# A change to a kernel

A Trainium2 kernel in raw Bass. Each change is traced through the code before it is run; then its result is given, and at the end why.

## The inputs

From the reference program:

~~~python
D_MODEL = 1024
BATCH = 1
SEQ = 256
DEPTH = 1
RET_HEADS = 8
RET_HEAD_DIM = 64
RET_WIDTH = RET_HEADS * RET_HEAD_DIM
RET_CHUNK = 128
MLA_HEADS = 8
MLA_NOPE_DIM = 64
MLA_ROPE_DIM = 32
MLA_V_DIM = 64
MLA_Q_RANK = 256
MLA_KV_RANK = 128
MLA_WIDTH = MLA_HEADS * MLA_V_DIM
MIX_WIDTH = RET_WIDTH + MLA_WIDTH
IN_WIDTH = 4 * RET_WIDTH + MLA_Q_RANK + MLA_KV_RANK + MLA_ROPE_DIM
D_FF = 2816
CONV_WIDTH = 3
Q_BLOCK = 128
ROPE_BASE = 10000.0
EPS = 1e-6
DEPTH_2 = 2
GRID_W = 64
CTX_LEN = 256
LN_EPS = 1e-5
HEAD_DIM = 64
N_HEADS_A = D_MODEL // (2 * HEAD_DIM)
V_DIM = 2 * HEAD_DIM
QK_W = N_HEADS_A * 2 * HEAD_DIM
V_W = N_HEADS_A * V_DIM
ATTN_OUT = V_W
ATTN_SCALE = HEAD_DIM ** -0.5
ROPE_AXIS_PAIRS = HEAD_DIM // 4
CHUNK = 128
SGU_GROUPS = 4
SGU_W = D_MODEL // 2
SGU_GC = SGU_W // SGU_GROUPS
AB_IN = 2 * QK_W + V_W + 2 * SGU_W
AB_OUT = ATTN_OUT + SGU_W
AB_SPLITS = [QK_W, 2 * QK_W, 2 * QK_W + V_W, 2 * QK_W + V_W + SGU_W]
POOL_WINDOWS = (2, 4, 8, 16)
P_HEADS = 8
def setup_inputs(seed=0):
    out = dict(first_inputs(seed))
    for name, value in second_inputs(seed + 1).items():
        if name != "x":
            out[name + "_2"] = value
    return out
def setup_inputs(seed=0):
    import zlib
    import numpy as np
    out = dict(_drawn_inputs(seed))
    spreads = {}
    factors = {'ret_gn_w': 21.324,
     'mla_q_norm_w': 8.0,
     'mla_kv_norm_w': 7.782,
     'ffn_norm_w': 3.328,
     'conv_b': 14.672,
     'ada_b_2': 2.952,
     'diff_lam_2': 5.43,
     'diff_norm_g_2': 21.4,
     'sgu_ln_g_2': 23.136,
     'sgu_ln_b_2': 47.829,
     'sgu_b_2': 7.76,
     'pool_scale_2': 4.804}
    for name, (base, spread) in spreads.items():
        noise = np.random.default_rng([zlib.crc32(name.encode()), seed]).standard_normal(out[name].shape)
        drawn = base * np.exp(spread * noise) if base else spread * noise
        out[name] = __import__('jax').numpy.asarray(drawn.astype(out[name].dtype))
    for name, factor in factors.items():
        out[name] = (out[name] * factor).astype(out[name].dtype)
    return out
~~~

## The kernel

This version passes the check below. Parts that the changes do not touch are left out, as marked.

~~~python
import math
import numpy as np
import concourse.bass as bass
# ... lines 4 to 10 stand in the diff
ACT = mybir.ActivationFunctionType
AX = mybir.AxisListType.X
SLOTS = 4
SPLITS = 3
# ... lines 15 to 20 left out
TWO_PI = 2.0 * math.pi
C1 = 6.28125
C2 = float(np.float32(np.floor((TWO_PI - C1) * 2.0 ** 20) / 2.0 ** 20))
# ... lines 24 to 29 stand in the diff
    for name, n in (("attn", 8), ("gn", 4), ("qn", 2), ("kvn", 1), ("ffn", 8), ("cw", 132), ("cb", 44),
                    ("dng", 1), ("sgb", 4), ("ps", 8), ("c", 8), ("cc", 8), ("fn", 8),
                    ("lg", 24), ("lb", 24)):
# ... lines 33 to 37 left out
T_PEER = (141, 431)
T_PIN, T_PG, T_PO, T_END = 413, 421, 423, 703
STAGE = ([(T_IN, "in"), (T_UQ, "lat"), (T_WO, "wo"), (T_UP, "up"), (T_DN, "dn"), (T_AB, "ab"), (T_ABO, "abo"),
          (T_PEER[0], "peer0"), (T_PIN, "pool"), (T_PEER[1], "peer1")])
# ... lines 42 to 44 left out
    def mark(self, *events, by=1):
        self.n += by
        for e in events:
            self.when[e] = self.n
        return self.sem, by
    def at(self, event):
        return self.sem, self.when[event] if self.strict else self.when.get(event, 1)
    def now(self):
        return self.sem, max(self.n, 1)
class Tally:
# ... lines 55 to 58 left out
    memset = iota = affine_select = dma_start = indirect_dma_start = wait_ge = then_inc = _nothing
def ada_plan():
# ... lines 61 to 64 left out
    for stage, n, k in room:
        here = plan[(stage, n)] = []
        for _ in range(k):
            if due is not None:
# ... lines 69 to 75 left out
    assert step == 96 and due is None
    return plan
ADA_PLAN = ada_plan()
# ... lines 79 to 84 stand in the diff
    def __init__(self, nc, A, out):
        self.nc, self.A, self.out = nc, A, out
        self.lines = {}
# ... lines 88 to 90 left out
        self.ring = f("ring", [128, SLOTS, 1024])
        self.spl = f("spl", [128, SPLITS, 2, 1024], F32R)
        self.hT = f("hT", [128, 2, 8, 256], F32R)
        self.ident = f("ident", [128, 128])
        self.iot = f("iot", [128, 128])
        self.ones = f("ones", [128, 128])
        self.cols = f("cols", [128, 288])
# ... lines 98 to 105 stand in the diff
        a = self.overlay
        self.xr = a("xr", 0, [128, 2, 1024])
        self.aring = a("aring", 2048, [128, ASLOTS, 1024])
# ... lines 109 to 157 left out
        self.S = a("S", 0, [128, 128, 256])
# ... lines 159 to 164 left out
        self.idx = a("idx", 30976, [128, 16, 16])
        self.idu = a("idu", 31232, [128, 16, 16], U32)
        self.bv = a("bv", 31488, [128, 8, 16])
# ... lines 168 to 179 stand in the diff
        self.mR = a("mR", 20480, [128, 2, 8, 256], F32R)
        self.ln = {}
        for key, at in (("abo", 30720), ("peer0", 2048), ("pool", 13312), ("peer1", 2048)):
            self.ln[key] = [a(f"{n}_{key}", at + i * 1024, [128, w]) for i, (n, w) in
# ... lines 184 to 186 left out
        self.src = self.weight_tiles()
        self.smat = 0
# ... lines 189 to 197 left out
        self.lst, self.lag, self.lnb = s(24), s(4), s(2)
        self.zs = s(8)
        self.ld = [self.line(f"ring{i}_loaded") for i in range(SLOTS)]
# ... lines 201 to 207 stand in the diff
        self.ada_pe = self.line("ada_pe")
        self.ada_act = self.line("ada_act")
# ... lines 210 to 216 stand in the diff
    def overlay(self, name, word, shape, dt=F32):
        return self.nc.alloc_sbuf_tensor_at(name, shape, dt, offset=self.base + 4 * (self.arena + word))
# ... lines 219 to 225 stand in the diff
            self.lines[name] = Line(self.nc.alloc_semaphore(f"s_{name}"))
        return self.lines[name]
    def stage(self, name):
        return self.line(f"{name}_pe"), self.line(f"{name}_act"), self.line(f"{name}_dve")
    def begin(self):
# ... lines 231 to 236 stand in the diff
        return self.spl[:, n % SPLITS, 0, :], self.spl[:, n % SPLITS, 1, :]
    def wcol(self, name, i=0):
        return self.cols[:, COLS[name] + i:COLS[name] + i + 1]
    def cols8(self, name, i=0):
        return self.cols[:, COLS[name] + 8 * i:COLS[name] + 8 * i + 8]
    def weight_tiles(self):
        A = self.A
        src = [A["w_in"][n] for n in range(20)]
        src += [A["w_uq"][k * 128:(k + 1) * 128, :] for k in range(2)]
        src.append(A["w_ukv"])
        src += [A["w_out"][n] for n in range(8)]
        for f in range(22):
            src += [A["w_up"][f], A["w_up"][f + 22]]
        src += [A["w_down"][k * 128:(k + 1) * 128, :] for k in range(22)]
        src += [A["ab_in"][(n + 24) % 32] for n in range(32)]
        src += [A["ab_out"][n] for n in range(12)]
        for l in range(2):
            if l:
                src += [A["pool_in"][n] for n in range(8)]
                src += [A["pool_grp"][n] for n in range(2)]
                src += [A["pool_out"][n] for n in range(8)]
            src += [A["peer_wq"][l, n] for n in range(16)]
            src += [A["peer_u"][l, n] for n in range(128)]
            src += [A["peer_v"][l, n] for n in range(128)]
        assert len(src) == T_END
        return src
# ... lines 263 to 272 left out
def pe_fold(q, P, slot):
    b = P.ps[7]
    for kind, i in ADA_PLAN[slot]:
        if kind != "fold":
            continue
# ... lines 278 to 292 left out
                q.matmul(b[:, 7:8], P.acc[:, z, 896:1024], P.ones[:, 0:1], start=True, stop=True).then_inc(
                    *P.ada_pe.mark(("cols", i, z), ("fold", i)))
# ... lines 295 to 301 stand in the diff
    q.wait_ge(*P.set_pool.at("ones"))
    for c in range(5):
# ... lines 304 to 320 left out
def pe_latents(q, P):
    ipe, iact, idve = P.stage("in")
    pe, act, dve = P.stage("lat")
    q.wait_ge(*P.set_pool.at("ident"))
# ... lines 325 to 337 left out
    for tb in range(2):
# ... lines 339 to 346 left out
    for i, (lo, hi) in enumerate(((0, 480), (480, 768))):
        for tb in range(2):
            o = P.ps[2 * i + tb][:, 0:hi - lo]
# ... lines 350 to 353 left out
            mm3(q, o, cut(both(cT), lambda v: v[:, 0, tb * 128:(tb + 1) * 128]), cut(s0, lambda v: v[:, lo:hi]),
                True, False)
            t = mm3(q, o, cut(both(cT), lambda v: v[:, 1, tb * 128:(tb + 1) * 128]), cut(s1, lambda v: v[:, lo:hi]),
# ... lines 357 to 361 left out
        for tb in range(2):
# ... lines 363 to 367 left out
def pe_retention(q, P):
# ... lines 369 to 383 left out
    for h in range(8):
# ... lines 385 to 388 left out
        c = slice(h * 64, h * 64 + 64)
# ... lines 390 to 396 left out
def pe_mla(q, P):
# ... lines 398 to 426 left out
    for h in range(10):
# ... lines 428 to 446 left out
        if h >= 2:
            g = h - 2
            s = P.sT[:, g % 2, :]
            c = slice(g * 64, g * 64 + 64)
# ... lines 451 to 457 left out
def pe_turns(q, P, pe, done, banks, nk, src, *first):
    nb = len(banks)
    for g0 in range(0, nk, 2 * nb):
        for tb in range(2):
            for k in range(g0, min(g0 + 2 * nb, nk)):
# ... lines 463 to 468 left out
                if k % 4 == 0 or k == g0:
                    q.wait_ge(*src(k, tb)[1])
                o = k % 2 * 256 + tb * 128
                t = q.transpose(b[:, o:o + 128], src(k, tb)[0], P.ident[:, :])
                if tb and k % 2:
                    t.then_inc(*pe.mark(("turn", k // 2)))
def pe_wo(q, P):
# ... lines 476 to 480 left out
    for c in range(2):
        for p in range(4):
            n = T_WO + 4 * c + p
            sl = pe_take(q, P, n)
            for ks in range(2):
                k = 2 * p + ks
                if c == 0:
                    q.wait_ge(*dve.at(("lo", k)))
# ... lines 489 to 499 left out
def pe_up(q, P):
    wpe, wact, wdve = P.stage("wo")
    pe, act, dve = P.stage("up")
    before = max(i for s in ADA_PLAN if s[0] in ("in", "ret", "mla", "wo") for kind, i in ADA_PLAN[s] if kind == "fold")
# ... lines 504 to 506 left out
    for f in range(22):
        b = P.ps[f % 4]
        for part in range(2):
# ... lines 510 to 518 left out
            for k in range(8):
                if f == 0 and part == 0:
                    q.wait_ge(*dve.at(("lo", k)))
# ... lines 522 to 532 left out
        for tb in range(2):
# ... lines 534 to 544 left out
def pe_ab(q, P):
# ... lines 546 to 551 left out
    for i, c in enumerate(AB_CHUNK):
        ctx = c in (2, 3, 4, 5)
        bb = (0, 1, 2, 3) if i % 2 == 0 else (4, 5, 6, 7)
        for p in range(4):
            n = T_AB + 4 * i + p
            sl = pe_take(q, P, n)
            for ks in range(2):
                k = 2 * p + ks
                for z in range(2 if ctx else 1):
                    if z and i == 4:
                        q.wait_ge(*dve.at(("cR", k)))
                    elif i == 0:
                        q.wait_ge(*dve.at(("lo", k)))
# ... lines 565 to 573 left out
    for tb in range(2):
# ... lines 575 to 597 left out
def pe_diff(q, P):
    bpe, bact, bdve = P.stage("ab")
    pe, act, dve = P.stage("da")
    for name, banks, src, col, fin in (("QT", (2, 3), P.Q, 0, "q"), ("KTc", (4, 5), P.KC, 0, None),
                                       ("KT", (6, 7), P.K, 0, "k")):
        done = dve if name == "KTc" else act
        for g in range(4):
# ... lines 605 to 613 left out
            for kk in (2 * g, 2 * g + 1):
                for tb in range(2):
# ... lines 616 to 620 left out
                    t = q.transpose(b[:, o:o + 128], src[:, tb, kk * 128:(kk + 1) * 128], P.ident[:, :])
            t.then_inc(*pe.mark((name, g)))
    def scores(n):
        h, tb = n // 2, n % 2
# ... lines 625 to 662 left out
def pe_abo(q, P):
    apE, aact, adve = P.stage("da")
    bdve = P.stage("ab")[2]
    pe, act, dve = P.stage("abo")
    def src(k, tb):
        return (P.MB[:, tb, k * 128:(k + 1) * 128],
                adve.at(("head", tb, k // 4 * 4)) if k < 8 else bdve.at(("gated", tb)))
    pe_turns(q, P, pe, lambda k: act.at(("turn", k)), (0, 1, 2, 3), 12, src,
             aact.at(("x", 14, 0)), aact.at(("x", 14, 1)), aact.at(("x", 15, 0)), aact.at(("x", 15, 1)))
    for c in range(2):
        for p in range(6):
            n = T_ABO + 6 * c + p
            sl = pe_take(q, P, n)
            for ks in range(2):
                k = 2 * p + ks
                if c == 0:
                    q.wait_ge(*dve.at(("lo", k)))
# ... lines 680 to 690 left out
def pe_pool(q, P):
    vpe, vact, vdve = P.stage("peer0")
    pe, act, dve = P.stage("pool")
    pe_turns(q, P, pe, None, (0, 1, 2, 3), 8,
             lambda k, tb: (P.xr[:, tb, k * 128:(k + 1) * 128], ln_out(vact, vdve, tb, k // 4)),
             vdve.at("gates1"), vact.at(("gelu", 63)), vact.at(("gelu", 62)), vdve.at("gates1"))
    for c in range(2):
        for p in range(4):
            n = T_PIN + 4 * c + p
            sl = pe_take(q, P, n)
            for ks in range(2):
                k = 2 * p + ks
                if c == 0:
                    q.wait_ge(*dve.at(("lo", k)))
# ... lines 705 to 722 left out
        for tb in range(2):
# ... lines 724 to 760 left out
def act_hi(q, P, n):
    while P.hi_next <= min(n, T_END - 1):
        m = P.hi_next
        w = P.src[m].shape[1]
        q.wait_ge(*P.ld[m % SLOTS].at(m))
        if m >= SPLITS:
            q.wait_ge(*P.used(m - SPLITS))
        q.activation(P.spl[:, m % SPLITS, 0, 0:w], P.ring[:, m % SLOTS, 0:w], ACT.Copy).then_inc(*P.hi.mark(m))
        P.hi_next += 1
def act_gates(q, P, slot):
    for kind, i in ADA_PLAN[slot]:
        l, qn = ADA_TASK[i if kind == "fold" else 0]
        if kind != "fold" or qn not in (2, 5):
            continue
# ... lines 775 to 784 left out
def act_row(q, P, name, dst, r, w=1024):
    q.dma_start(dst, P.A["rows"][r:r + 1, 0:w].to_broadcast([128, w])).then_inc(
        *P.line(f"{name}_loaded").mark(name, by=16))
def act_ln_rows(q, P, key, l, j):
    gb, lg, lb, yy = P.ln[key]
    r = 2 * l + j
    q.wait_ge(*P.line(f"gate{r}_stored").at("row"))
    q.dma_start(gb[:, :], P.gsc[r:r + 1, :].to_broadcast([128, 1024])).then_inc(
        *P.line(f"{key}_gb_loaded").mark(f"{key}_gb", by=16))
    act_row(q, P, f"{key}_lg", lg[:, :], 1 + 2 * r)
    act_row(q, P, f"{key}_lb", lb[:, :], 2 + 2 * r)
def act_in(q, P):
    A = P.A
# ... lines 798 to 803 left out
    act_hi(q, P, 1)
# ... lines 805 to 808 left out
    act_hi(q, P, 2)
# ... lines 810 to 813 left out
    q.wait_ge(*P.set_dve.at("eps"))
    q.activation(P.cs[:, 0, :, :], kk, ACT.Sin, scale=-1.0, bias=P.eps1[:, 2:3]).then_inc(*act.mark("cos"))
    for n in range(20):
        c = n // 4
        act_hi(q, P, n + 2)
# ... lines 819 to 836 left out
def act_latents(q, P):
    ipe, iact, idve = P.stage("in")
    pe, act, dve = P.stage("lat")
    act_hi(q, P, T_UKV)
# ... lines 841 to 847 left out
        for tb in range(2):
# ... lines 849 to 854 left out
    for i, (lo, hi) in enumerate(((0, 480), (480, 768))):
        for tb in range(2):
            q.wait_ge(*pe.at(("mq", i, tb)))
            q.activation(P.mq[:, tb, lo // 96:hi // 96, :].rearrange("p h d -> p (h d)"),
                         P.ps[2 * i + tb][:, 0:hi - lo], ACT.Copy, scale=P.rs2[:, tb:tb + 1]).then_inc(
# ... lines 860 to 862 left out
        for tb in range(2):
# ... lines 864 to 867 left out
    act_hi(q, P, T_WO + 2)
# ... lines 869 to 873 left out
    for tb in range(2):
# ... lines 875 to 878 left out
    for tb in range(2):
# ... lines 880 to 911 left out
def act_wo(q, P):
    mdve = P.stage("mla")[2]
    pe, act, dve = P.stage("wo")
    for k in range(8):
        if k % 2 == 0:
            q.wait_ge(*pe.at(("turn", k // 2)))
        if k >= 4:
            q.wait_ge(*dve.at(("lo", k - 4)))
# ... lines 920 to 925 left out
    for c in range(2):
        for p in range(4):
            act_hi(q, P, T_WO + 4 * c + p + 2)
            act_gates(q, P, ("wo", 4 * c + p))
        for tb in range(2):
# ... lines 931 to 938 left out
def act_consts_ab(q, P):
    A = P.A
# ... lines 941 to 949 left out
def act_up(q, P):
# ... lines 951 to 954 left out
        q.activation(half(P.hn, 0, c), half(P.xr, 0, c), ACT.Copy, scale=P.rs4[:, 0:1]).then_inc(
            *act.mark(("hn", 0, c)))
# ... lines 957 to 963 left out
    for f in range(22):
        for part in range(2):
            act_hi(q, P, T_UP + 2 * f + part + 2)
# ... lines 967 to 977 left out
def act_down(q, P):
    pe, act, dve = P.stage("dn")
    for k in range(22):
        act_hi(q, P, T_DN + k + 2)
# ... lines 982 to 985 left out
    for tb in range(2):
# ... lines 987 to 994 left out
        q.activation(half(P.xr, 0, c), half(P.xr, 0, c), ACT.Copy, scale=P.rs5[:, 0:1]).then_inc(
            *act.mark(("xn", 0, c)))
# ... lines 997 to 1002 left out
def act_ab(q, P):
# ... lines 1004 to 1007 left out
    for i, c in enumerate(AB_CHUNK):
        bb = 0 if i % 2 == 0 else 4
        for p in range(4):
            act_hi(q, P, T_AB + 4 * i + p + 2)
        if i == 0:
            q.wait_ge(*dact.at(("sq", 1, 1)))
        for tb in range(2):
# ... lines 1015 to 1031 left out
def act_diff(q, P):
# ... lines 1033 to 1035 left out
    act_ln_rows(q, P, "abo", 0, 0)
# ... lines 1037 to 1069 left out
def act_ln(q, P, key, act, dve):
    gb, lg, lb, yf = P.ln[key]
    yy = yf[:, :].rearrange("p (t n) -> p t n", t=2)
    for tb in range(2):
# ... lines 1074 to 1082 left out
def act_abo(q, P):
    pe, act, dve = P.stage("abo")
    for k in range(12):
        if k % 2 == 0:
            q.wait_ge(*pe.at(("turn", k // 2)))
        if k >= 4:
            q.wait_ge(*dve.at(("lo", k - 4)))
# ... lines 1090 to 1097 left out
    for n in range(12):
        act_hi(q, P, T_ABO + n + 2)
    act_ln(q, P, "abo", act, dve)
def act_peer(q, P, l):
    T = T_PEER[l]
    before = P.stage(("abo", "pool")[l])
    pe, act, dve = P.stage(f"peer{l}")
    key = ("abo", "pool")[l]
    tmp = P.ln[key][3][:, :].rearrange("p (a n) -> p a n", a=4)
# ... lines 1107 to 1109 left out
    q.wait_ge(*dve.at(("lo", 7)))
# ... lines 1111 to 1113 left out
    for f in range(16):
        act_hi(q, P, T + f + 2)
# ... lines 1116 to 1120 left out
        for tb in range(2):
# ... lines 1122 to 1126 left out
    for p in range(32):
        act_u(q, P, l, p)
        if p % 16 == 12:
            q.wait_ge(*dve.at(("gtop", p // 16)))
            q.activation(P.ij[:, 2, :], P.ij[:, 2, :], ACT.Exp).then_inc(*act.mark(("gexp", p // 16)))
    for g in range(32):
        if g == 31:
            act_ws(q, P, l, 0)
            act_ws(q, P, l, 1)
        act_u(q, P, l, 32 + g)
    for j in range(128):
        if j < 62 or 64 <= j < 126:
            act_ws(q, P, l, j + 2)
        act_hi(q, P, T + 144 + j + 2)
# ... lines 1141 to 1146 left out
def act_u(q, P, l, p):
    T = T_PEER[l] + 16
    pe, act, dve = P.stage(f"peer{l}")
    act_hi(q, P, T + 2 * p + 3)
# ... lines 1151 to 1153 left out
    elif p == 32:
        q.wait_ge(*dve.at(("route", 1)))
    q.activation(P.S[:, 2 * p:2 * p + 2, :].rearrange("p j t -> p (j t)"), P.ps[1 + p % 2][:, :],
                 ACT.Gelu_apprx_tanh).then_inc(*act.mark(("gelu", p)))
def act_ws(q, P, l, j):
    pe, act, dve = P.stage(f"peer{l}")
    if j % 64 == 0:
        q.wait_ge(*dve.at(("gm", j // 64, 31)))
    if j >= 3:
        q.wait_ge(*pe.at(("v", j - 3)))
    q.activation(P.Ws[:, j % 3, 0, :], P.S[:, j, :], ACT.Copy).then_inc(*act.mark(("ws", j)))
def act_pool(q, P):
    vpe, vact, vdve = P.stage("peer0")
# ... lines 1167 to 1170 left out
    tmp = P.ln["peer0"][3][:, :].rearrange("p (a n) -> p a n", a=4)
    act_turned(q, pe, act, P.ps, tmp, P.adc[:, 1, 1, :], P.adc[:, 1, 0, :])
    for c in range(2):
        for p in range(4):
            act_hi(q, P, T_PIN + 4 * c + p + 2)
        for tb in range(2):
            q.wait_ge(*pe.at(("k", c, 7, tb)))
            q.activation(half(P.pp, tb, c), P.ps[4 + 2 * c + tb][:, :], ACT.Copy).then_inc(*act.mark(("pp", c, tb)))
    for g in range(4):
# ... lines 1180 to 1184 left out
        if g % 2:
            act_hi(q, P, T_PG + g // 2 + 2)
    for n in range(8):
        act_hi(q, P, T_PO + n + 2)
# ... lines 1189 to 1203 left out
def hilo(q, L, dst, k, x, *event):
    q.tensor_copy(dst[:, 0, k, :], x).then_inc(*L.mark())
    q.wait_ge(*L.now())
    q.tensor_tensor(dst[:, 1, k, :], x, dst[:, 0, k, :].bitcast(F32), ALU.subtract).then_inc(*L.mark(*event))
# ... lines 1208 to 1234 left out
def dve_rope(q, L, dst, x, hf, cosA, sinA, scr, event):
    heads = x.shape[1]
    cb = bc(cosA.unsqueeze(1), [128, heads, hf])
    sb = bc(sinA.unsqueeze(1), [128, heads, hf])
# ... lines 1239 to 1246 left out
    q.tensor_tensor(dst[:, :, 0:hf], t1, t2, ALU.subtract).then_inc(*L.mark())
# ... lines 1248 to 1258 left out
    q.wait_ge(*act.at("sd" + name))
    q.reciprocal(rs, rs).then_inc(*L.mark("rs" + name))
def dve_in(q, P):
# ... lines 1262 to 1267 stand in the diff
            q.wait_ge(*P.line(f"xT{k // 4}_loaded").at("xT"))
        q.tensor_scalar(P.xTf[:, k, :], P.xTf[:, k, :], P.wcol("attn", k), None, ALU.mult).then_inc(*dve.mark())
# ... lines 1270 to 1276 left out
    for tb in range(2):
# ... lines 1278 to 1282 left out
    q.tensor_scalar(kk, kk, MAGIC, None, ALU.subtract).then_inc(*dve.mark())
# ... lines 1284 to 1317 left out
        for tb in range(2):
# ... lines 1319 to 1322 left out
def dve_retention(q, P):
# ... lines 1324 to 1333 left out
    def ropes(tb):
# ... lines 1335 to 1344 left out
        q.tensor_copy(P.mk[:, tb, :, 64:96], bc(kpe, [128, 8, 32])).then_inc(*dve.mark(("mkr", tb)))
# ... lines 1346 to 1352 left out
def dve_mla(q, P):
# ... lines 1354 to 1362 left out
    for h in range(10):
# ... lines 1364 to 1376 left out
        for tb in range(2):
# ... lines 1378 to 1380 left out
            if h == 1:
# ... lines 1382 to 1386 left out
                q.tensor_tensor(v, v, bc(m.unsqueeze(2), [128, 8, 64]), ALU.subtract).then_inc(
# ... lines 1388 to 1393 left out
            elif h == 3:
# ... lines 1395 to 1397 left out
                q.tensor_tensor(v, v, bc(w.unsqueeze(2), [128, 8, 64]), ALU.mult).then_inc(*dve.mark())
# ... lines 1399 to 1408 left out
    for tb in range(2):
        q.tensor_tensor(P.mixed[:, tb, 512:1024].rearrange("p (h d) -> p h d", d=64),
                        P.ps[tb][:, :].rearrange("p (h d) -> p h d", d=64), bc(r3[:, :, tb:tb + 1], [128, 8, 64]),
                        ALU.mult).then_inc(*dve.mark(("mix", "m", tb)))
def dve_wo(q, P):
    pe, act, dve = P.stage("wo")
    for k in range(8):
        q.wait_ge(*act.at(("turn", k)))
        hilo(q, dve, P.hT, k, P.tmpR[:, k // 2 % 2, k % 2 * 256:k % 2 * 256 + 256], ("lo", k))
# ... lines 1418 to 1421 left out
        for tb in range(2):
# ... lines 1423 to 1426 left out
def dve_up(q, P):
# ... lines 1428 to 1433 left out
    for k in range(8):
        q.wait_ge(*act.at(("turn", k)))
        hilo(q, dve, P.hT, k, P.tmpf[:, k // 2, k % 2 * 256:k % 2 * 256 + 256], ("lo", k))
# ... lines 1437 to 1461 left out
    for tb in range(2):
# ... lines 1463 to 1481 left out
def dve_ab(q, P):
    pe, act, dve = P.stage("ab")
    dve_folds(q, P, dve)
    for k in range(8):
        q.wait_ge(*act.at(("turn", k)))
        hilo(q, dve, P.hT, k, P.tmpb[:, k // 2, k % 2 * 256:k % 2 * 256 + 256], ("lo", k))
    q.wait_ge(*P.line("fnr_loaded").at("fnr"))
    for tb in range(2):
# ... lines 1490 to 1524 left out
    q.tensor_tensor(P.lam, P.lm[:, 3:4], P.lm[:, 2:3], ALU.subtract).then_inc(*dve.mark())
    q.wait_ge(*dve.now())
    q.tensor_scalar(P.lam, P.lam, LAM_INIT, None, ALU.subtract).then_inc(*dve.mark("lam"))
    for tb in range(2):
# ... lines 1529 to 1534 left out
def dve_gate_norm(q, P, pe, act, dve):
    q.wait_ge(*P.line("slg_loaded").at("slg"))
    q.wait_ge(*P.line("slb_loaded").at("slb"))
    for tb in range(2):
# ... lines 1539 to 1545 left out
    for tb in range(2):
# ... lines 1547 to 1550 left out
        q.tensor_scalar(o, o, ag[:, 0:1], ag[:, 1:2], ALU.subtract, ALU.mult).then_inc(*dve.mark())
# ... lines 1552 to 1555 left out
def dve_diff(q, P):
# ... lines 1557 to 1579 left out
    def head_rms(h0):
# ... lines 1581 to 1586 left out
        c = slice(h0 * 128, h0 * 128 + 512)
        for tb in range(2):
            q.tensor_tensor(P.MB[:, tb, c].rearrange("p (h d) -> p h d", d=128),
                            P.Q[:, tb, c].rearrange("p (h d) -> p h d", d=128),
                            bc(hr[:, tb, h0:h0 + 4].unsqueeze(2), [128, 4, 128]), ALU.mult).then_inc(
# ... lines 1592 to 1608 left out
def dve_ln(q, P, key, pe, act, dve):
    gb, lg, lb, yf = P.ln[key]
    yy = yf[:, :].rearrange("p (t n) -> p t n", t=2)
    b0 = lambda tb, c: P.ps[4 + 2 * tb + c][:, :]
    q.wait_ge(*P.line(f"{key}_gb_loaded").at(f"{key}_gb"))
    for tb in range(2):
# ... lines 1615 to 1631 left out
        if tb:
            q.tensor_scalar(half(P.xr, 1, 0), o[0], ag[:, 0:1], ag[:, 1:2], ALU.subtract, ALU.mult).then_inc(
# ... lines 1634 to 1636 left out
def dve_abo(q, P):
    bdve = P.stage("ab")[2]
    pe, act, dve = P.stage("abo")
    q.tensor_scalar(P.dg, P.wcol("dng"), 1.0 - LAM_INIT, None, ALU.mult).then_inc(*dve.mark("dg"))
    for k in range(12):
        q.wait_ge(*act.at(("turn", k)))
        hilo(q, dve, P.MT, k, P.tmpm[:, k // 2 % 2, k % 2 * 256:k % 2 * 256 + 256], ("lo", k))
    dve_ln(q, P, "abo", pe, act, dve)
def dve_weighted(q, P, key, pe, dve):
    gb, lg, lb, yy = P.ln[key]
    q.wait_ge(*P.line(f"{key}_lg_loaded").at(f"{key}_lg"))
    q.wait_ge(*P.line(f"{key}_lb_loaded").at(f"{key}_lb"))
    for tb in range(2):
        for c in range(2):
            x = half(P.xr, tb, c)
            q.tensor_tensor(x, x, lg[:, c * 512:(c + 1) * 512], ALU.mult).then_inc(*dve.mark(("xg", tb, c)))
    for tb in range(2):
        for c in range(2):
            x = half(P.xr, tb, c)
            q.wait_ge(*dve.at(("xg", tb, c)))
            q.tensor_tensor(x, x, lb[:, c * 512:(c + 1) * 512], ALU.add).then_inc(*dve.mark(("xw", tb, c)))
def dve_modulated(q, P, key, pe, act, dve):
    tmp = P.ln[key][3][:, :].rearrange("p (a n) -> p a n", a=4)
# ... lines 1660 to 1684 stand in the diff
    x4 = P.idx[:, :, :].rearrange("p (h z) a -> p h z a", z=2)
    q.tensor_tensor(P.cand[:, :].rearrange("p (h a b) -> p h a b", h=8, a=16),
                    bc(v4[:, :, 0, :].unsqueeze(3), [128, 8, 16, 16]),
# ... lines 1688 to 1705 stand in the diff
    q.wait_ge(*dve.now())
    q.tensor_tensor(P.ij[:, 2, :].rearrange("p (h c) -> p h c", c=16), P.bv[:, :, :],
                    bc(P.bv[:, :, 0:1], [128, 8, 16]), ALU.subtract).then_inc(*dve.mark(("gtop", tb)))
    q.tensor_scalar(P.bqu[:, 0, :], P.bpu[:, :], 4, None, ALU.logical_shift_right).then_inc(*dve.mark())
    q.tensor_scalar(P.bqu[:, 1, :], P.bpu[:, :], 15, None, ALU.bitwise_and).then_inc(*dve.mark())
    q.wait_ge(*dve.now())
    q.tensor_copy(P.bq[:, :, :], P.bqu[:, :, :]).then_inc(*dve.mark())
# ... lines 1713 to 1723 stand in the diff
    gt = P.ij[:, 2, :].rearrange("p (h c) -> p h c", c=16)
    q.wait_ge(*act.at(("gexp", tb)))
    q.tensor_reduce(P.zs, gt, AX, ALU.add).then_inc(*dve.mark())
    q.wait_ge(*dve.now())
# ... lines 1728 to 1792 stand in the diff
def dve_pool(q, P):
# ... lines 1794 to 1799 stand in the diff
        q.wait_ge(*pe.at(("m", pair)))
        q.tensor_copy(x.rearrange("p a t -> p (a t)"), P.ps[pair % 2][:, :]).then_inc(*dve.mark(("mTf", pair)))
        q.wait_ge(*dve.now())
        q.tensor_copy(hi, x).then_inc(*dve.mark())
        q.wait_ge(*dve.now())
        q.tensor_tensor(lo, x, hi.bitcast(F32), ALU.subtract).then_inc(*dve.mark(("m_lo", pair)))
# ... lines 1806 to 1809 left out
def dve_out(q, P):
# ... lines 1811 to 1815 left out
    for c in range(2):
        x, w = half(P.xr, 1, c), slice(c * 512, (c + 1) * 512)
# ... lines 1818 to 1836 left out
def pe_peer(q, P, l):
    T = T_PEER[l]
    b4act, b4dve = P.stage(("abo", "pool")[l])[1:]
# ... lines 1840 to 1846 left out
    for f in range(16):
        n = T + f
# ... lines 1849 to 1851 left out
        for k in range(8):
            if f == 0:
                q.wait_ge(*dve.at(("lo", k)))
# ... lines 1855 to 1862 left out
        for tb in range(2):
# ... lines 1864 to 1871 left out
    for p in range(32):
        pe_u(q, P, l, p)
        if p % 16 == 13:
            tb = p // 16
            q.wait_ge(*dve.at(("gsoft", tb)))
            q.wait_ge(*(dve.at(("rtout", 0)) if tb else act.at(("q", 4))))
# ... lines 1878 to 1889 left out
def pe_u(q, P, l, p):
# ... lines 1891 to 1893 left out
    for d in range(2):
        n = T_PEER[l] + 16 + 2 * p + d
# ... lines 1896 to 1900 left out
def pe_scatter(q, P, l, half_, r):
    pe, act, dve = P.stage(f"peer{l}")
    b = P.ps[3 if r % 2 else 0]
    if half_ == 0 and r < 2:
        q.wait_ge(*(act.at(("q", 7)) if r else dve.at(("rtout", 1))))
    else:
        q.wait_ge(*dve.at(("gm", half_, r - 2) if r >= 2 else ("gm", 0, 30 + r)))
    for g in (2 * r, 2 * r + 1):
# ... lines 1909 to 1916 stand in the diff
    n = T_PEER[l] + 144 + j
    sl = pe_take(q, P, n)
    q.wait_ge(*dve.at(("ws", j)))
    for tb in range(2):
        for c in range(2):
            if j == 0:
                q.wait_ge(*act.at(("sc", tb, 8 + 4 * c)))
            t = mm3(q, P.ps[4 + 2 * tb + c][:, :], cut(both(P.Ws[:, j % 3, :, :]), lambda v: v[:, tb * 128:(tb + 1) * 128]),
# ... lines 1925 to 1943 left out
def pool_program(q, P):
    c = P.set_pool
# ... lines 1946 to 1949 left out
                    pattern=[[-1, 128]], channel_multiplier=1).then_inc(*c.mark("ident"))
    q.iota(P.iot[:, :], pattern=[[1, 128]], base=0, channel_multiplier=0,
# ... lines 1952 to 1961 stand in the diff
    q.wait_ge(*P.line("peer1_lg_loaded").at("peer1_lg"))
    q.wait_ge(*P.line("peer1_lb_loaded").at("peer1_lb"))
    for c in range(2):
        x, w = half(P.xr, 0, c), slice(c * 512, (c + 1) * 512)
        q.wait_ge(*ln_out(act, dve, 0, c))
        q.tensor_tensor(x, x, lg[:, w], ALU.mult).then_inc(*end.mark())
        q.wait_ge(*end.now())
        q.tensor_tensor(x, x, lb[:, w], ALU.add).then_inc(*end.mark(("out", 0, c)))
# ... lines 1970 to 1976 stand in the diff
    k = s % 8
    if s >= ASLOTS:
# ... lines 1979 to 1981 left out
def sp_ada_bias(q, P, i):
# ... lines 1983 to 1985 left out
    else:
        q.wait_ge(*P.set_pool.at("abr0"))
# ... lines 1988 to 1992 left out
    after = {}
    for (stage, n), here in ADA_PLAN.items():
        after.setdefault(ADA_AFTER[stage](n), []).extend(s for kind, s in here if kind == "step")
    return after
def sp_program(q, P):
# ... lines 1998 to 2001 left out
    for n in range(1, SLOTS):
# ... lines 2003 to 2008 left out
    for n in range(SLOTS, T_END):
        for l in range(2):
            if n == T_PEER[l] + 6:
# ... lines 2012 to 2016 left out
            elif n == T_PEER[l] + 211:
# ... lines 2018 to 2028 left out
    for tb in range(2):
        for c in range(2):
            w = slice(c * 512, (c + 1) * 512)
# ... lines 2032 to 2042 left out
    P = Plan(nc, A, out)
# ... lines 2044 to 2048 left out
def _shape_constants():
    f = np.float32
    inv = (np.float32(10000.0) ** (-np.arange(0, 64, 2, dtype=f) / f(64))).astype(f)
    lg = np.log1p(-np.power(2.0, -5.0 - np.arange(8, dtype=np.float64)))
    j = np.arange(128)[:, None]
    i = np.arange(256)[None, :]
    m = np.zeros((128, 8, 384), f)
    for h in range(8):
        for lo, jb, ii in ((0, 0, i), (256, 1, i[:, 128:])):
            d = ii - (j + 128 * jb)
            v = np.where(d >= 0, np.exp(lg[h] * np.maximum(d, 0)), 0.0) * 0.125
            m[:, h, lo:lo + v.shape[1]] = v
    am = np.zeros((128, 384), f)
    q = np.arange(128)[:, None]
    am[:, 0:128] = np.where(np.arange(128)[None, :] <= q, 0.0, NEG)
    am[:, 128:384] = np.where(np.arange(256)[None, :] <= q + 128, 0.0, NEG)
    row = np.repeat(np.arange(4, dtype=f), 64)
    col = np.tile(np.arange(64, dtype=f), 4)
    inv2 = (np.float32(10000.0) ** (-np.arange(16, dtype=f) / f(16))).astype(f)
    ang = np.concatenate([row[:, None] * inv2, col[:, None] * inv2], -1).astype(f)
    c, s = np.cos(ang).astype(f), np.sin(ang).astype(f)
    tab = np.stack([c * f(0.125), s * f(0.125), c, s]).reshape(4, 2, 128, 32).transpose(2, 0, 1, 3)
    pm = np.zeros((4, 256, 256), f)
    for g, w in enumerate((2, 4, 8, 16)):
        for p in range(256):
            lo, hi = max(p - w // 2, 0), min(p + w - w // 2, 256)
            pm[g, lo:hi, p] = 1.0 / (hi - lo)
            pm[g, p, p] -= 1.0
    pm = pm.reshape(4, 2, 128, 256).transpose(2, 0, 1, 3)
    return {"invf": np.ascontiguousarray(np.broadcast_to(inv, (128, 32))), "rmask": m, "amask": am,
            "tab": np.ascontiguousarray(tab), "pm": np.ascontiguousarray(pm)}
def _two_k(w, width=512):
    k, n = w.shape
    nc_ = -(-n // width)
    o = np.zeros((nc_, k // 256, 128, 2, width), w.dtype)
    v = w.reshape(k // 256, 2, 128, n)
    for c in range(nc_):
        part = v[:, :, :, c * width:(c + 1) * width]
        o[c, :, :, :, 0:part.shape[3]] = part.transpose(0, 2, 1, 3)
    return o.reshape(-1, 128, 2 * width)
def _by_col(w):
    k, n = w.shape
    return np.ascontiguousarray(w.reshape(k // 128, 128, n // 128, 128).transpose(2, 1, 0, 3)).reshape(
        n // 128, 128, (k // 128) * 128)
def _col(v):
    return np.asarray(v).reshape(-1, 128).T
def kernel(**inputs):
# ... lines 2096 to 2102 left out
    a["xT"] = I["x"][0].T
    a["ctxT"] = I["ctx_2"][0].T
    a["pos"] = I["positions"].reshape(2, 128).T
# ... lines 2106 to 2144 left out
    for name, v in a.items():
        v = _np.ascontiguousarray(v)
        arrays[f"in_{name}"] = v
        aps[name] = nc.dram_tensor(f"in_{name}", v.shape, _mybir.dt.from_np(v.dtype), kind="ExternalInput").ap()
# ... lines 2149 to 2152 left out
~~~

## The check

Each version is built for the chip and then run in the instruction-level simulator with its race detector on. The run must end, and the outputs must be finite and agree with the reference within bounds. A version can fail by a data race, a semaphore race, a deadlock, NaN or inf, wrong values, a read of memory that it has not written, or a refusal by the build. The simulator fills memory that was never written with NaN and refuses most reads of bytes that still belong to an earlier tile.

## Change 1, to the kernel above

~~~diff
--- before.py
+++ after.py
@@ -4,7 +4,7 @@
 from concourse import mybir
 F32 = mybir.dt.float32
 F32R = mybir.dt.float32r
-BF16 = mybir.dt.bfloat16
+F16 = mybir.dt.float16
 U32 = mybir.dt.uint32
 I32 = mybir.dt.int32
 ALU = mybir.AluOpType
@@ -24,6 +24,7 @@
 C3 = float(np.float32(TWO_PI - C1 - C2))
 MAGIC = 12582912.0
 MSC = (64 + 32) ** -0.5
+GSCALE = 32768.0
 COLS = {}
 def _cols():
     at = 0
@@ -79,6 +80,13 @@
 ADA_TASK = [(l, qn) for l in range(2) for qn in range(6)]
 def ada_two(i):
     return i < 2
+def lo_on_dve(n):
+    for T in T_PEER:
+        if T <= n < T + 80:
+            return (n - T) % 2 == 1
+        if T + 80 <= n < T + 272:
+            return True
+    return False
 def bc(ap, shape):
     return ap.to_broadcast(shape)
 class Plan:
@@ -98,8 +106,9 @@
         self.adc = f("adc", [128, 2, 4, 8])
         self.adx = f("adx", [128, 2, 8])
         self.RT = f("RT", [128, 2, 256])
-        self.GP = f("GP", [128, 256, 3], BF16)
-        self.sm = f("sm", [128, 512])
+        self.G = f("G", [128, 2, 256])
+        self.iot16 = f("iot16", [128, 128], F16)
+        self.sm = f("sm", [128, 320])
         self.eps1 = f("eps1", [128, 8])
         self.arena = self.at_word
         self.ps = [nc.alloc_psum_tensor(f"ps{i}", [128, 512], F32) for i in range(8)]
@@ -168,12 +177,11 @@
         self.bpu = a("bpu", 31616, [128, 128], U32)
         self.bqu = a("bqu", 31744, [128, 2, 128], U32)
         self.bq = a("bq", 32000, [128, 2, 128])
-        self.gx = a("gx", 32256, [128, 128])
+        self.g16 = a("g16", 32256, [128, 128], F16)
         self.ij = a("ij", 32384, [128, 3, 128])
-        self.Ab = a("Ab", 32768, [128, 2, 4, 128], BF16)
-        self.Bb = a("Bb", 33280, [128, 2, 4, 3, 64], BF16)
-        self.Eb = a("Eb", 34048, [128, 2, 4, 64], BF16)
-        self.Ws = a("Ws", 34304, [128, 3, 2, 256], F32R)
+        self.Ab = a("Ab", 32768, [128, 4, 4, 128], F16)
+        self.Bb = a("Bb", 33792, [128, 4, 4, 2, 64], F16)
+        self.Ws = a("Ws", 34816, [128, 3, 2, 256], F32R)
         self.pp = a("pp", 7168, [128, 2, 1024])
         self.pm = a("pm", 9216, [128, 4, 2, 256])
         self.mTf = a("mTf", 11264, [128, 8, 256])
@@ -201,7 +209,8 @@
         self.ald = [self.line(f"ada{i}_loaded") for i in range(ASLOTS)]
         self.abl = [self.line(f"adab{i}_loaded") for i in range(2)]
         self.hi = self.line("split_hi")
-        self.lo = self.line("split_lo")
+        self.lo_pool = self.line("split_lo_pool")
+        self.lo_dve = self.line("split_lo_dve")
         self.set_pool = self.line("consts_pool")
         self.set_dve = self.line("consts_dve")
         self.ada_dve = self.line("ada_dve")
@@ -210,7 +219,7 @@
         self.stored = self.line("stored")
         self.begin()
     def fixed(self, name, shape, dt=F32):
-        words = int(np.prod(shape[1:])) * (2 if dt == BF16 else 4) // 4
+        words = int(np.prod(shape[1:])) * (2 if dt == F16 else 4) // 4
         t = self.nc.alloc_sbuf_tensor_at(name, shape, dt, offset=self.base + 4 * self.at_word)
         self.at_word += words
         return t
@@ -219,7 +228,7 @@
     def small(self, n):
         a = self.smat
         self.smat += n
-        assert self.smat <= 512
+        assert self.smat <= 320
         return self.sm[:, a:a + n]
     def line(self, name):
         if name not in self.lines:
@@ -231,6 +240,9 @@
         for x in self.lines.values():
             x.n = 0
         self.hi_next = 0
+        self.lo_next = 0
+    def lo_at(self, n):
+        return (self.lo_dve if lo_on_dve(n) else self.lo_pool).at(n)
     def used(self, n):
         return self.line([s for t, s in STAGE if t <= n][-1] + "_pe").at(("used", n))
     def tile(self, n):
@@ -295,7 +307,7 @@
 def fold_out(P, i):
     return (P.ada_act if ADA_TASK[i][1] in (2, 5) else P.ada_dve).at(("fold", i))
 def pe_take(q, P, n):
-    q.wait_ge(*P.lo.at(n))
+    q.wait_ge(*P.lo_at(n))
     return P.tile(n)
 def pe_in(q, P):
     pe, act, dve = P.stage("in")
@@ -1262,6 +1274,8 @@
     pe, act, dve = P.stage("in")
     for i, v in enumerate((EPS, LN_EPS, math.pi / 2, 0.0)):
         q.memset(P.eps1[:, i:i + 1], v).then_inc(*P.set_dve.mark(*(["eps"] if i == 3 else [])))
+    q.wait_ge(*P.set_pool.at("iota"))
+    q.tensor_copy(P.iot16[:, :], P.iot[:, :]).then_inc(*P.set_dve.mark("iot16"))
     q.wait_ge(*P.line("cols_loaded").at("cols"))
     for k in range(8):
         if k % 4 == 0:
@@ -1660,25 +1674,29 @@
     for k in range(8):
         q.wait_ge(*act.at(("turn", k)))
         hilo(q, dve, P.hT, k, tmp[:, k // 2, k % 2 * 256:k % 2 * 256 + 256], ("lo", k))
-    dve_weighted(q, P, key, pe, dve)
 def dve_route_top(q, P, l, tb, act, dve):
     sc = P.sc[:, tb]
     for g in range(16):
         if g % 4 == 0:
             q.wait_ge(*act.at(("sc", tb, g)))
         q.max(P.vals[:, g, 0:8], sc[:, g, :]).then_inc(*dve.mark(("v", tb, g)))
+    dve_lo(q, P)
     for g in range(16):
         q.wait_ge(*dve.at(("v", tb, g)))
         q.max_index(P.idu[:, g, 0:8], P.vals[:, g, 0:8], sc[:, g, :]).then_inc(*dve.mark(("i", tb, g)))
+    dve_lo(q, P)
     for g in range(16):
         q.wait_ge(*dve.at(("i", tb, g)))
         q.match_replace(sc[:, g, :], P.vals[:, g, 0:8], sc[:, g, :], NEG).then_inc(*dve.mark(("m", tb, g)))
+    dve_lo(q, P)
     for g in range(16):
         q.wait_ge(*dve.at(("m", tb, g)))
         q.max(P.vals[:, g, 8:16], sc[:, g, :]).then_inc(*dve.mark(("v2", tb, g)))
+    dve_lo(q, P)
     for g in range(16):
         q.wait_ge(*dve.at(("v2", tb, g)))
         q.max_index(P.idu[:, g, 8:16], P.vals[:, g, 8:16], sc[:, g, :]).then_inc(*dve.mark())
+    dve_lo(q, P)
     q.wait_ge(*dve.now())
     q.tensor_copy(P.idx[:, :, :], P.idu[:, :, :]).then_inc(*dve.mark())
     v4 = P.vals[:, :, :].rearrange("p (h z) a -> p h z a", z=2)
@@ -1688,18 +1706,23 @@
                     bc(v4[:, :, 1, :].unsqueeze(2), [128, 8, 16, 16]), ALU.add).then_inc(*dve.mark())
     bu = P.bpu[:, :].rearrange("p (h c) -> p h c", c=16)
     ch = P.cand[:, :].rearrange("p (h n) -> p h n", h=8)
+    dve_lo(q, P)
     q.wait_ge(*dve.now())
     for h in range(8):
         q.max(P.bv[:, h, 0:8], ch[:, h, :]).then_inc(*dve.mark(("bv", tb, h)))
+    dve_lo(q, P)
     for h in range(8):
         q.wait_ge(*dve.at(("bv", tb, h)))
         q.max_index(bu[:, h, 0:8], P.bv[:, h, 0:8], ch[:, h, :]).then_inc(*dve.mark(("bi", tb, h)))
+    dve_lo(q, P)
     for h in range(8):
         q.wait_ge(*dve.at(("bi", tb, h)))
         q.match_replace(ch[:, h, :], P.bv[:, h, 0:8], ch[:, h, :], NEG).then_inc(*dve.mark(("bm", tb, h)))
+    dve_lo(q, P)
     for h in range(8):
         q.wait_ge(*dve.at(("bm", tb, h)))
         q.max(P.bv[:, h, 8:16], ch[:, h, :]).then_inc(*dve.mark(("bv2", tb, h)))
+    dve_lo(q, P)
     for h in range(8):
         q.wait_ge(*dve.at(("bv2", tb, h)))
         q.max_index(bu[:, h, 8:16], P.bv[:, h, 8:16], ch[:, h, :]).then_inc(*dve.mark())
@@ -1713,11 +1736,13 @@
     e3 = P.eq[:, :].rearrange("p (n a) -> p n a", a=16)
     e4 = P.eq[:, :].rearrange("p (h c a) -> p h c a", h=8, c=16)
     for z in range(2):
+        dve_lo(q, P)
         q.wait_ge(*dve.now())
         q.tensor_tensor(e3, bc(P.iot[:, 0:16].unsqueeze(1), [128, 128, 16]),
                         bc(P.bq[:, z, :].unsqueeze(2), [128, 128, 16]), ALU.is_equal).then_inc(*dve.mark())
         q.wait_ge(*dve.now())
         q.tensor_tensor(e4, e4, bc(x4[:, :, z, :].unsqueeze(2), [128, 8, 16, 16]), ALU.mult).then_inc(*dve.mark())
+        dve_lo(q, P)
         q.wait_ge(*dve.now())
         q.tensor_reduce(P.ij[:, z, :], e3, AX, ALU.add).then_inc(*dve.mark(("ij", tb)))
 def dve_route_out(q, P, l, tb, pe, act, dve):
@@ -1728,65 +1753,90 @@
     q.reciprocal(P.zs, P.zs).then_inc(*dve.mark())
     q.wait_ge(*dve.now())
     q.tensor_tensor(gt, gt, bc(P.zs.unsqueeze(2), [128, 8, 16]), ALU.mult).then_inc(*dve.mark(("gsoft", tb)))
+    c = slice(tb * 128, (tb + 1) * 128)
     q.wait_ge(*pe.at(("rt", tb)))
-    q.tensor_copy(P.RT[:, :, tb * 128:(tb + 1) * 128], P.ps[0][:, 0:256].rearrange("p (z t) -> p z t", z=2)).then_inc(
-        *dve.mark())
-    q.tensor_copy(P.gx[:, :], P.ps[0][:, 256:384]).then_inc(*dve.mark(("rtout", tb)))
-    for j in range(3):
-        g = P.GP[:, tb * 128:(tb + 1) * 128, j]
-        q.wait_ge(*dve.now())
-        q.tensor_copy(g, P.gx[:, :]).then_inc(*dve.mark(("route", tb)))
-        if j < 2:
-            q.wait_ge(*dve.now())
-            q.tensor_tensor(P.gx[:, :], P.gx[:, :], g, ALU.subtract).then_inc(*dve.mark())
-def dve_gbuild(q, P, half_, g, pe, dve):
-    i, t0 = g % 2, 4 * g
-    if half_ or g >= 2:
-        q.wait_ge(*pe.at(("scat", half_ - (g < 2), (g - 2) % 64)))
-    q.tensor_tensor(P.Ab[:, i, :, :], bc(P.iot[:, :].unsqueeze(1), [128, 4, 128]),
-                    bc(P.RT[:, 0, t0:t0 + 4].unsqueeze(2), [128, 4, 128]), ALU.is_equal).then_inc(*dve.mark())
-    q.tensor_tensor(P.Eb[:, i, :, :], bc(P.iot[:, 64 * half_:64 * half_ + 64].unsqueeze(1), [128, 4, 64]),
-                    bc(P.RT[:, 1, t0:t0 + 4].unsqueeze(2), [128, 4, 64]), ALU.is_equal).then_inc(*dve.mark())
+    q.tensor_copy(P.RT[:, :, c], P.ps[0][:, 0:256].rearrange("p (z t) -> p z t", z=2)).then_inc(*dve.mark())
+    q.tensor_scalar(P.G[:, 0, c], P.ps[0][:, 256:384], GSCALE, None, ALU.mult).then_inc(*dve.mark(("rtout", tb)))
     q.wait_ge(*dve.now())
-    q.tensor_tensor(P.Bb[:, i, :, :, :], bc(P.Eb[:, i, :, :].unsqueeze(2), [128, 4, 3, 64]),
-                    bc(P.GP[:, t0:t0 + 4, :].unsqueeze(3), [128, 4, 3, 64]), ALU.mult).then_inc(
-        *dve.mark(("gab", half_, g)))
+    q.tensor_copy(P.g16[:, :], P.G[:, 0, c]).then_inc(*dve.mark())
+    q.wait_ge(*dve.now())
+    q.tensor_tensor(P.G[:, 1, c], P.G[:, 0, c], P.g16[:, :], ALU.subtract).then_inc(*dve.mark(("route", tb)))
+def dve_gbuild(q, P, half_, r, pe, dve):
+    if half_ or r >= 2:
+        q.wait_ge(*pe.at(("scat", half_ - (r < 2), 2 * ((r - 2) % 32) + 1)))
+    for g in (2 * r, 2 * r + 1):
+        for u in range(4):
+            t = 4 * g + u
+            q.tensor_scalar(P.Ab[:, g % 4, u, :], P.iot16[:, :], P.RT[:, 0, t:t + 1], None, ALU.is_equal).then_inc(
+                *dve.mark())
+            for j in range(2):
+                q.tensor_scalar(P.Bb[:, g % 4, u, j, :], P.iot16[:, 64 * half_:64 * half_ + 64],
+                                P.RT[:, 1, t:t + 1], P.G[:, j, t:t + 1], ALU.is_equal, ALU.mult).then_inc(
+                    *dve.mark(*([("gab", half_, g)] if u == 3 and j else [])))
 def dve_gates(q, P, half_, r, pe, act, dve):
-    w = P.S[:, 64 * half_:64 * half_ + 64, 8 * r:8 * r + 8].rearrange("p j t -> p t j")
-    g = P.ps[3 if r % 2 else 0][:, :].rearrange("p (t j) -> p t j", j=64)
+    w = P.S[:, 64 * half_:64 * half_ + 64, 8 * r:8 * r + 8]
+    g = P.ps[3 if r % 2 else 0][:, :].rearrange("p (t j) -> p j t", j=64)
     q.wait_ge(*pe.at(("scat", half_, 2 * r + 1)))
     if r == 0:
         q.wait_ge(*act.at(("gelu", 32 * half_ + 31)))
-    q.tensor_tensor(w, g, w, ALU.mult).then_inc(*dve.mark(("gm", half_, r), *(["gates1"] if half_ and r == 31 else [])))
+    q.scalar_tensor_tensor(out=w, in0=g, scalar=1.0 / GSCALE, in1=w, op0=ALU.mult, op1=ALU.mult).then_inc(
+        *dve.mark(("gm", half_, r), *(["gates1"] if half_ and r == 31 else [])))
+def dve_lo(q, P, upto=None):
+    while upto is None or P.lo_next <= upto:
+        n = P.lo_next
+        P.lo_next += 1
+        if lo_on_dve(n):
+            w = P.src[n].shape[1]
+            q.wait_ge(*P.hi.at(n))
+            q.tensor_tensor(P.spl[:, n % SPLITS, 1, 0:w], P.ring[:, n % SLOTS, 0:w],
+                            P.spl[:, n % SPLITS, 0, 0:w].bitcast(F32), ALU.subtract).then_inc(*P.lo_dve.mark(n))
+            if upto is None:
+                return
 def dve_ws(q, P, j, act, dve):
     q.wait_ge(*act.at(("ws", j)))
     q.tensor_tensor(P.Ws[:, j % 3, 1, :], P.S[:, j, :], P.Ws[:, j % 3, 0, :].bitcast(F32), ALU.subtract).then_inc(
         *dve.mark(("ws", j)))
 def dve_peer(q, P, l):
+    T = T_PEER[l]
     pe, act, dve = P.stage(f"peer{l}")
-    dve_modulated(q, P, ("abo", "pool")[l], pe, act, dve)
+    key = ("abo", "pool")[l]
+    dve_modulated(q, P, key, pe, act, dve)
+    dve_lo(q, P, T + 2)
+    dve_weighted(q, P, key, pe, dve)
+    dve_lo(q, P, T + 16)
     for tb in range(2):
         q.wait_ge(*dve.now())
         dve_route_top(q, P, l, tb, act, dve)
+        dve_lo(q, P, T + 16 + 30 + 32 * tb)
         dve_route_out(q, P, l, tb, pe, act, dve)
+    dve_lo(q, P, T + 16 + 65)
+    q.wait_ge(*P.set_dve.at("iot16"))
     q.wait_ge(*dve.now())
     dve_gbuild(q, P, 0, 0, pe, dve)
-    dve_gbuild(q, P, 0, 1, pe, dve)
-    for half_ in range(2):
-        for r in range(32):
-            dve_gates(q, P, half_, r, pe, act, dve)
-            if half_ == 0 and r == 31:
-                q.wait_ge(*dve.now())
-                dve_ws(q, P, 0, act, dve)
-                dve_ws(q, P, 1, act, dve)
-            if r < 31 or half_ == 0:
-                h2, r2 = (half_, r + 1) if r < 31 else (1, 0)
-                dve_gbuild(q, P, h2, 2 * r2, pe, dve)
-                dve_gbuild(q, P, h2, 2 * r2 + 1, pe, dve)
-            for j in (2 * r + 2, 2 * r + 3):
-                if half_ and j < 64:
-                    dve_ws(q, P, j, act, dve)
-    for j in range(64, 128):
+    for r in range(32):
+        dve_lo(q, P, T + 16 + 66 + 2 * r)
+        dve_gates(q, P, 0, r, pe, act, dve)
+        if r < 31:
+            dve_gbuild(q, P, 0, r + 1, pe, dve)
+        else:
+            q.wait_ge(*dve.now())
+            dve_ws(q, P, 0, act, dve)
+            dve_ws(q, P, 1, act, dve)
+            dve_gbuild(q, P, 1, 0, pe, dve)
+        dve_lo(q, P, T + 16 + 67 + 2 * r)
+    for r in range(32):
+        dve_lo(q, P, T + 144 + 2 * r + 2)
+        dve_gates(q, P, 1, r, pe, act, dve)
+        if r < 31:
+            dve_gbuild(q, P, 1, r + 1, pe, dve)
+            dve_ws(q, P, 2 * r + 2, act, dve)
+        dve_lo(q, P, T + 144 + 2 * r + 3)
+        if r < 31:
+            dve_ws(q, P, 2 * r + 3, act, dve)
+    dve_ws(q, P, 64, act, dve)
+    dve_ws(q, P, 65, act, dve)
+    for j in range(66, 128):
+        dve_lo(q, P, T + 144 + j)
         dve_ws(q, P, j, act, dve)
     q.wait_ge(*P.line("x_back").at(l))
     dve_ln(q, P, f"peer{l}", pe, act, dve)
@@ -1794,6 +1844,7 @@
     vact, vdve = P.stage("peer0")[1:]
     pe, act, dve = P.stage("pool")
     dve_modulated(q, P, "peer0", pe, act, dve)
+    dve_weighted(q, P, "peer0", pe, dve)
     for pair in range(4):
         x = P.mTf[:, 2 * pair:2 * pair + 2, :]
         hi, lo = P.mR[:, 0, 2 * pair:2 * pair + 2, :], P.mR[:, 1, 2 * pair:2 * pair + 2, :]
@@ -1909,8 +1960,8 @@
         q.wait_ge(*dve.at(("gab", half_, g)))
         for u in range(4):
             o = g % 2 * 256 + u * 64
-            for j in range(3):
-                t = q.matmul(b[:, o:o + 64], P.Ab[:, g % 2, u, :], P.Bb[:, g % 2, u, j, :], start=j == 0, stop=j == 2)
+            for j in range(2):
+                t = q.matmul(b[:, o:o + 64], P.Ab[:, g % 4, u, :], P.Bb[:, g % 4, u, j, :], start=j == 0, stop=j == 1)
         t.then_inc(*pe.mark(("scat", half_, g)))
 def pe_v(q, P, l, j):
     pe, act, dve = P.stage(f"peer{l}")
@@ -1952,10 +2003,12 @@
            allow_small_or_imprecise_dtypes=True).then_inc(*c.mark("iota"))
     q.memset(P.abr[:, :, :], 0.0).then_inc(*c.mark("abr0"))
     for n in range(T_END):
+        if lo_on_dve(n):
+            continue
         w = P.src[n].shape[1]
         q.wait_ge(*P.hi.at(n))
         q.tensor_tensor(P.spl[:, n % SPLITS, 1, 0:w], P.ring[:, n % SLOTS, 0:w],
-                        P.spl[:, n % SPLITS, 0, 0:w].bitcast(F32), ALU.subtract).then_inc(*P.lo.mark(n))
+                        P.spl[:, n % SPLITS, 0, 0:w].bitcast(F32), ALU.subtract).then_inc(*P.lo_pool.mark(n))
     gb, lg, lb, yy = P.ln["peer1"]
     act, dve = P.stage("peer1")[1:]
     end = P.line("end_pool")
@@ -1970,7 +2023,7 @@
 def sp_load(q, P, n):
     w = P.src[n].shape[1]
     if n >= SLOTS:
-        q.wait_ge(*P.lo.at(n - SLOTS))
+        q.wait_ge(*P.lo_at(n - SLOTS))
     q.dma_start(P.ring[:, n % SLOTS, 0:w], P.src[n]).then_inc(*P.ld[n % SLOTS].mark(n, by=16))
 def sp_ada(q, P, s):
     l, qn = ADA_TASK[s // 8]
~~~

### Trace

1. Hunks in order.
- Imports and constants: BF16 becomes F16; `GSCALE = 32768.0`.
- `lo_on_dve(n)`: for each peer base T, odd offsets in T..T+79 and every offset in T+80..T+271.
- Fixed SBUF: `GP` leaves, `G` and `iot16` arrive, `sm` goes from 512 to 320 words.
- Overlay: `g16`, `Ab` and `Bb` with four slots, `Eb` gone, `Ws` moved to 34816.
- Semaphores: `split_lo` becomes `split_lo_pool` and `split_lo_dve`; `lo_at` chooses. `pe_take` and `sp_load` use it.
- `dve_in`: casts `iot` to `iot16`.
- `dve_modulated` loses `dve_weighted`, which its callers now call.
- `dve_route_top`: gains `dve_lo` calls. `dve_route_out`, `dve_gbuild`, `dve_gates`: fp16 two-term gates, scaled.
- `dve_peer`: new order with `dve_lo(..., upto)`. `pe_scatter`: two terms and `g % 4`. `pool_program`: skips the DVE tiles.

2. Space. Fixed words: 4096 + 6144 + 4096 + 384 + 288 + 64 + 16 + 512 (`RT`) + 512 (`G`) + 64 + 320 + 8 = 16504. `Ws` ends at 34816 + 1536 = 36352. The sum is 52856 words = 211424 bytes up to the end of `Ws`, and about 208 KiB = 212992 bytes is usable. It fits, as far as the printed lines show; the line that sets `base` is left out. Fixed growth is 512 + 64 - 384 - 192 = 0. `Ab` is 4*4*128 fp16 = 1024 words, 32768..33792; `Bb` is 4*4*2*64 fp16 = 1024 words, up to 34816. No overlap. Whether all `small` calls stay within 320 depends on lines left out.

3. fp16 values. A softmax gate is at most 1, so G is at most 32768, below fp16's 65504. `g16` is written, then subtracted after a wait, and `G[:, 1]` is the remainder. `Bb` with j=0 multiplies `G[:, 0]`, rounded to fp16 on output, which equals `g16`; j=1 adds the remainder. `scalar_tensor_tensor` divides by GSCALE. It has one PSUM input (`g`) and one SBUF input (`w`), which is legal for VectorE. The values hold up.

4. `Ab`/`Bb` reuse. Round r writes slots (2r)%4 and (2r+1)%4, last read by round r-2, groups 2r-4 and 2r-3. The wait is on `("scat", half, 2*((r-2)%32)+1)`, which is group 2r-3. For half 1, r=0 it is scat(0, 61), slots 0 and 1, last used by groups 60 and 61. Closed. `("gab", half_, g)` is marked on the last write of a group, on DVE's in-order queue, as before.

5. `iot16`: written after `P.set_pool.at("iota")`, read after `P.set_dve.at("iot16")`. Closed.

6. `dve_weighted` moved behind `dve_lo(T + 2)`. That call takes only T+1, which needs hi(T+1) and therefore load T+1. Whatever SP does at n == T+6, loads to T+5 are issued before it, and load T+5 needs lo(T+1), already issued by then. No cycle is seen.

7. Does the routing phase stall? `dve_route_top` has 14 single `dve_lo` calls, 10 before gtop. For tb=0 these take offsets 17..35 before gtop and 37..43 after, then `dve_lo(T+46)` takes 45. ACT reaches `act_u(12)`, which issues hi up to 16+24+3 = 43, before its wait on gtop(0). So the 10 calls before gtop need at most hi(35), which is available. Offset 45 needs `act_u(13)`, which comes after gexp(0), and used(42), which PE reaches in `pe_u(13)` before waiting on gsoft(0). For tb=1 the offsets are 47..65 before gtop, with hi up to 75 issued by `act_u(28)`. Then come 67..73, and 75 and 77; hi(77) comes from `act_u(29)`. It runs.

8. Half 0 scatter phase, DVE against ACT. Before the loop, `dve_lo(T+81)` leaves `lo_next` at T+82. In trip r DVE runs `dve_lo(T + 16 + 66 + 2r)`, then `dve_gates(0, r)`, then gbuild, then `dve_lo(T+83+2r)`. ACT trip g runs `act_u(32+g)`, whose first act is `act_hi(T + 16 + 2p + 3)`, that is T+83+2g.
- r=0: needs hi(T+82); `act_u(32)` issues through T+83 before its wait on route(1). Met.
- r=15: needs hi(T+112); `act_u(47)` issues through T+113. Met if PE advances.
- r=30: needs hi(T+142), then T+143; `act_u(62)` issues through 16+124+3 = T+143. Met. `lo_next` becomes T+144 and `hi_next` becomes T+144.

9. Last trip, r=31. DVE runs `dve_lo(T + 16 + 66 + 62)` = `dve_lo(T+144)` before `dve_gates(q, P, 0, 31, ...)`. Since `lo_next` is T+144 and `lo_on_dve(T+144)` is true (80 <= 144 < 272), it executes `q.wait_ge(*P.hi.at(T+144))`. Who issues hi(T+144)? ACT's trip g=31 is `if g == 31: act_ws(0); act_ws(1)` and only then `act_u(63)`, whose `act_hi(T+145)` emits it. `act_ws(0)` has j % 64 == 0, so it runs `q.wait_ge(*dve.at(("gm", 0, 31)))`. That event is marked only by `dve_gates(0, 31)`, which stands behind the DVE wait.

10. Could something release it? `P.hi` gains one per tile in order, so the count for T+144 is met only by that tile's activation, and only `act_hi` emits these. The last `act_hi` before g=31 reaches T+143. The lines left out inside `act_u` come after its `act_hi`, where p=62 has its wait before the gelu; nothing printed suggests a further split there. ScalarE and VectorE queues are strict FIFO by the Trainium skill's page "TensorE: Matmul & The Clock Gate", so neither instruction can be passed. In the version before, GpSimd took lo(T+144) on its own queue and DVE went straight to the gates, so the cycle is new.

11. Half 1: trip r needs hi(T+144+2r+2), and ACT's j loop issues `act_hi(T+146+j)`, after `act_ws(j+2)` where j < 62 or 64 <= j < 126. The PE interleaving there is left out; the run stops earlier in any case.

12. Weighing. The cycle is DVE waits hi(T+144), ACT waits gm(0,31), gm(0,31) stands behind DVE. It is fixed by program order and holds on every schedule, first in peer layer 0 with T=141 (tile 285). No earlier race or refusal appears in the printed lines. The remaining doubt is `small`'s 320-word assertion and the unseen `base`. The forecast is a deadlock.

Verdict before the run: it deadlocks (chance of passing: 4 in 100).

### Result

The version deadlocked.

~~~text
DeadlockException: Deadlock detected!
simulate(): machine quiescent with 53 timeline(s) still parked — deadlock:
  core 0 I-19262: parked on SemWait { wait: SyncWait { sync_type: semaphore, id: 152, ant_name: Some("s_peer0_dve"), wait_mode: sem_ge_imm, wait_value: Some(1102), wait_reg: None }, receive_overhead_ns: 8 }
  core 0 I-24536: parked on SemWait { wait: SyncWait { sync_type: semaphore, id: 110, ant_name: Some("s_split_hi"), wait_mode: sem_ge_imm, wait_value: Some(286), wait_reg: None }, receive_overhead_ns: 7 }
  core 0 I-29523: parked on SemWait { wait: SyncWait { sync_type: semaphore, id: 110, ant_name: Some("s_split_hi"), wait_mode: sem_ge_imm, wait_value: Some(414), wait_reg: None }, receive_overhead_ns: 35 }
[cut]
~~~

## Trying a fix

Step 9 found this cycle: `s_split_hi` 286 is VectorE's wait for tile 285, `s_peer0_dve` 1102 likely ScalarE's for `("gm", 0, 31)`; 414 is GpSimd's for tile 413. Trip 31 must gate first, so its later `dve_lo` takes both tiles. Half 1's last trip has the same order.

~~~diff
--- before.py
+++ after.py
@@ -1815,5 +1815,6 @@
     dve_gbuild(q, P, 0, 0, pe, dve)
     for r in range(32):
-        dve_lo(q, P, T + 16 + 66 + 2 * r)
+        if r < 31:
+            dve_lo(q, P, T + 16 + 66 + 2 * r)
         dve_gates(q, P, 0, r, pe, act, dve)
         if r < 31:
@@ -1826,5 +1827,6 @@
         dve_lo(q, P, T + 16 + 67 + 2 * r)
     for r in range(32):
-        dve_lo(q, P, T + 144 + 2 * r + 2)
+        if r < 31:
+            dve_lo(q, P, T + 144 + 2 * r + 2)
         dve_gates(q, P, 1, r, pe, act, dve)
         if r < 31:
~~~

`dve_gates(0, 31)` now waits on no tile beyond T+143, so ScalarE passes `act_ws(0)` and issues T+144 and T+145 in `act_u(63)`; the trip's later `dve_lo(T+145)` subtracts both. In half 1 `dve_lo(T+209)` likewise takes T+208 and T+209. No count or space total changes. The risk is the PE order of scatters and `pe_v` in left-out lines, and faults in half 1 that the deadlock hid. A pass is likely. Chance of passing: 83 in 100.

The patched version passed the check.

The run confirms that gating first in half 0's trip 31 removes the deadlock (the patched version was not run on a chip). The patch cures it, at the cost of subtracting one tile per half, T+144 and T+208, after those gates instead of before them; T+145 and T+209 stood behind them already. "must gate first" is too strong: it is one order that breaks the cycle. Half 1's hunk rests on left-out `act_ws(64)` placement; no run tested it alone.

## Why change 1 failed

The rule is program order on strict FIFO queues: a wait is met only if its producer does not itself stand, directly or through other queues, behind a wait on an event later in the waiter's own queue. It comes from the code's order and the Trainium skill's page "TensorE: Matmul & The Clock Gate". Before the change GpSimd took this remainder on its own queue, so VectorE reached the gates. A chip would hang on the same waits (not run).

The trace in hindsight. The forecast was right, with the real cause: counted over the printed lines, `("gm", 0, 31)` is mark 1102 of `s_peer0_dve`, the value in the message. Step 9 decided it, and step 10 excluded another source for `hi`. Recounted and found to hold: 14 single calls with 10 before gtop, `act_u(12)` to offset 43, `act_u(62)` to T+143, scat(0, 61), and, up to the end of `Ws`, 52856 words = 211424 bytes. The run reaching the simulator settles the doubts of steps 2 and 12 about `small` and `base`, as far as the build goes. Steps 6, 8 and 10 leaned on left-out lines of SP, PE and `act_u`. Step 11 left half 1 open; the patched version completes it in the simulator, with its last trip reordered as well. No second fault showed.

To carry over. When work moves from a free-running queue onto an engine that also feeds other stages, compare for each round, the last above all, the highest tile it now waits for with what the producing engine issues before it waits, directly or through another queue, for an event that this engine marks only later.
